# A change to a kernel

A Trainium2 kernel in raw Bass. Each change is traced through the code before it is run; then its result is given, and at the end why.

## The inputs

From the reference program:

~~~python
D_MODEL = 1024
BATCH = 1
SEQ = 1024
DEPTH = 1
DEC_BATCH = 8
DEC_SEQ = 4
PAST_LEN = 512
PAGE_SIZE = 128
HEAD_DIM = 64
MIX_W = D_MODEL
RW_W = MIX_W // 2
ATT_W = MIX_W - RW_W
RW_HEADS = RW_W // HEAD_DIM
ATT_HEADS = ATT_W // HEAD_DIM
IDX_HEADS = 4
IDX_DIM = 64
MAX_TOPK = 256
Q_BLOCK = 128
W_LORA = 64
A_LORA = 64
G_LORA = 128
GN_EPS = 64e-5
LN_EPS = 1e-5
D_FF = 11 * D_MODEL // 4
CONV_W = 3
NUM_BUCKETS = 32
MAX_DISTANCE = 128
DEEPNORM_ALPHA = (2 * DEPTH) ** 0.25
DEEPNORM_BETA = (8 * DEPTH) ** -0.25
SHIFT_COLS = 3 * RW_W + W_LORA + A_LORA + G_LORA
ATT_COLS = 3 * ATT_W + IDX_HEADS * IDX_DIM + IDX_DIM + IDX_HEADS
IN_COLS = SHIFT_COLS + ATT_COLS
kernel_name = 'rwkv7_dsa_hybrid_step'
~~~

The reference program's inputs, by name, type and shape:

~~~text
x_prompt: float32 [1, 1024, 1024]
x_sample: float32 [8, 4, 1024]
cache_k: float32 [1, 40, 128, 8, 64]
cache_v: float32 [1, 40, 128, 8, 64]
cache_kidx: float32 [1, 40, 128, 64]
page_table: int32 [8, 4]
state_wkv: float32 [1, 8, 8, 64, 64]
state_shift: float32 [1, 8, 1, 1792]
state_conv: float32 [1, 8, 2, 2816]
rel_bias: float32 [32, 8]
w_in: float32 [1, 1024, 3652]
shift_mu: float32 [1, 1792]
rw_w0: float32 [1, 512]
rw_w_up: float32 [1, 64, 512]
rw_a0: float32 [1, 512]
rw_a_up: float32 [1, 64, 512]
rw_g_up: float32 [1, 128, 512]
rw_k_k: float32 [1, 512]
rw_k_a: float32 [1, 512]
rw_r_k: float32 [1, 8, 64]
rw_gn_g: float32 [1, 512]
rw_gn_b: float32 [1, 512]
w_out: float32 [1, 1024, 1024]
ln1_g: float32 [1, 1024]
ln1_b: float32 [1, 1024]
ffn_w_up: float32 [1, 1024, 5632]
ffn_conv_w: float32 [1, 3, 2816]
ffn_conv_b: float32 [1, 2816]
ffn_w_down: float32 [1, 2816, 1024]
ln2_g: float32 [1, 1024]
ln2_b: float32 [1, 1024]
~~~

## The kernel

This version passes the check below. Parts that the changes do not touch are left out, as marked.

~~~python
import math
from contextlib import ExitStack
import numpy as np
import concourse.bass as bass
from concourse import mybir
F32 = mybir.dt.float32
F16 = mybir.dt.float16
I32 = mybir.dt.int32
U32 = mybir.dt.uint32
ALU = mybir.AluOpType
ACT = mybir.ActivationFunctionType
AX = mybir.AxisListType
P = 128
DM = 1024
T = 1024
NB, NT = 8, 4
NS = NB * NT
TOK = T + NS
KT = DM // P
D = 64
H = 8
HP = H // 2
TQ = T // P
IH = 4
PAST = 512
# ... lines 26 to 29 left out
FF = 2816
FT = FF // P
# ... lines 32 to 36 left out
SLAB = 256
XS, WSC = 16.0, 256.0
UN = 1.0 / (XS * WSC)
# ... lines 40 to 45 left out
MX0 = XT0 + KT * TOK
WR0 = MX0 + KT * TOK
NRING, NSTAGE = 4, 2
SW = KT * SLAB
WS0 = WR0 + NRING * SW
CO0 = WS0 + NSTAGE * SW
G0 = CO0 + 1700
END = 53200
SL_QI, SL_KI, SL_V, SL_Q, SL_K, SL_RW, SL_OUT = 0, 1, 2, 4, 6, 8, 15
SL_UP = SL_OUT + 4
SL_DN = SL_UP + FT
DN_G = (8, 8, 6)
NSLAB = SL_DN + 4 * len(DN_G)
def off(j):
    return P * j * (j + 1) // 2
class Banks:
    def __init__(self):
        self.names, self.by, self.nth = {}, [], []
    def add(self, name, by):
        assert name not in self.names
        self.names[name] = len(self.by)
        self.nth.append(self.by.count(by) + 1)
        self.by.append(by)
    def number(self, name):
        return self.names[name]
# ... lines 71 to 106 left out
def plan_banks():
    b = Banks()
    b.last_of_slab = {}
    def cols(slab, halves=(0, 1), by=("act", "act")):
        for m in halves:
            for n in range(3):
                b.add(("col", slab, m, n), by[m])
        b.last_of_slab[slab] = len(b.by) - 1
    def token_rows(slab, by, first=1, ahead=None):
# ... lines 116 to 120 left out
        b.last_of_slab[slab] = len(b.by) - 1
# ... lines 122 to 125 left out
    for n, (j, k0) in enumerate(INDEX_BLOCKS):
# ... lines 127 to 141 left out
    for kind, u in att_order():
# ... lines 143 to 238 left out
def ln1_order():
    steps = []
    for t in range(TQ + 1 + 2):
# ... lines 242 to 245 left out
        if t >= 2:
            steps.append(("t1", t - 2))
        if t == TQ:
            steps += [("up", (0, 0)), ("up", (1, 0))]
        if t == TQ + 1:
# ... lines 251 to 256 stand in the diff
    token_rows(SL_OUT, "dve", OUT_EARLY)
    token_rows(SL_OUT + 1, "dve")
    for kind, t in ln1_order():
        if kind == "t1":
# ... lines 261 to 266 left out
        for w in (SL_OUT + 2, SL_OUT + 3):
            b.add(("part", w) if kind == "part" else ("row", w, t), "dve")
            b.last_of_slab[w] = len(b.by) - 1
    for f in range(FT):
# ... lines 271 to 278 stand in the diff
            for pair in (0, TQ, *range(1, TQ // 2)):
                b.add(("dn", n, pair), "dve")
# ... lines 281 to 313 left out
CONST_AT, N_CONST = {}, 0
# ... lines 315 to 322 left out
    before, upto = j < t, j <= t
# ... lines 324 to 338 left out
RCONST_AT, N_RCONST = {}, 0
# ... lines 340 to 342 left out
def step_kernel(nc, i, o):
    ctx = ExitStack()
    with ctx:
        arena = ctx.enter_context(nc.sbuf_tensor("arena", [P, END], F32))
        banks = [ctx.enter_context(nc.psum_tensor(f"bank{n}", [P, 512], F32)) for n in range(8)]
        def sem(name):
            return ctx.enter_context(nc.semaphore(name))
        def words(at, *shape):
            n = int(np.prod(shape))
            a = arena[:, at:at + n]
            if len(shape) == 2:
                return a.rearrange("p (a b) -> p a b", b=shape[1])
            if len(shape) == 3:
                return a.rearrange("p (a b c) -> p a b c", b=shape[1], c=shape[2])
            if len(shape) == 4:
                return a.rearrange("p (a b c d) -> p a b c d", b=shape[1], c=shape[2], d=shape[3])
            return a
        def halves(at, *shape):
            n = int(np.prod(shape))
            a = arena[:, at:at + n // 2].bitcast(F16)
            if len(shape) == 2:
                return a.rearrange("p (a b) -> p a b", b=shape[1])
            return a
        XH, XL = halves(XT0, KT, TOK), halves(XT0 + KT * TOK // 2, KT, TOK)
        half = KT // 2 * TOK
        MXH = [halves(MX0 + q * half, KT // 2, TOK) for q in range(2)]
        MXL = [halves(MX0 + q * half + half // 2, KT // 2, TOK) for q in range(2)]
# ... lines 370 to 378 stand in the diff
            cursor[0] += int(np.prod(shape))
            assert cursor[0] <= G0
            return words(at, *shape)
        CON = const(N_CONST)
        def con(name, *shape):
            at, n = CONST_AT[name]
# ... lines 385 to 390 left out
        PAR = const(N_PAR)
        MU, W0, A0, KKP, KAP, RKP, GNG, GNB = (
            PAR[:, a:a + n] for a, n in ((0, 14), (14, 4), (18, 4), (22, 4), (26, 4), (30, 4), (34, 4), (38, 4)))
        CW = PAR[:, 42:42 + 4 * FT].rearrange("p (a f) -> p a f", a=4)
        SSH = PAR[:, 130:130 + RWT * NB].rearrange("p (a b) -> p a b", b=NB)
        SCV = PAR[:, 242:242 + FT * NB * 2].rearrange("p (a b) -> p a b", b=NB * 2)
# ... lines 397 to 401 left out
        SMALL = const(64)
        BITC = const(1)
        OMMU, W0H, A0H, KAPH, OMKAH, GNEPS = const(RWT), const(4), const(4), const(4), const(4), const(1)
        QT = words(G0, HP, TOK)
        KTT = words(G0 + HP * TOK, HP, TOK)
# ... lines 407 to 428 left out
        QIB = words(G0 + HP * TOK + NB // 2 * PAST, NB // 2, 2 * NT * IH)
# ... lines 430 to 440 left out
        SKB = [words(WR0 + q * SW, PG, HP, P) for q in range(4)]
        SVB = [words(WR0 + q * SW, PG, H * D) for q in range(4)]
        SP = words(WS0, 2, LS)
# ... lines 444 to 452 left out
        slab_in = [sem(f"slab_in{s}") for s in range(NSTAGE)]
        slab_hi, slab_scaled, slab_lo = sem("slab_hi"), sem("slab_scaled"), sem("slab_lo")
        filled = sem("filled")
        freed = {"act": sem("freed_by_act"), "dve": sem("freed_by_dve")}
# ... lines 457 to 480 left out
        plan = plan_banks()
        def bank(name):
            return banks[plan.number(name) % 8]
        def open_bank(pe, name):
            n = plan.number(name)
            if n >= 8:
                pe.wait_ge(freed[plan.by[n - 8]], plan.nth[n - 8])
            return banks[n % 8]
        def wait_job(eng, name):
            eng.wait_ge(filled, plan.number(name) + 1)
            return bank(name)
        def emptied(eng, name):
            n = plan.number(name)
            eng.wait_ge(freed[plan.by[n]], plan.nth[n])
        outs = [0]
        def out_dma(eng, dst, src):
            outs[0] += 1
            return eng.dma_start(dst, src).then_inc(outs_done, 16)
# ... lines 499 to 638 left out
        KS, RS, THA, SG = (region(HT) for _ in range(4))
# ... lines 640 to 649 left out
        VS, BE, GA = (region(HT) for _ in range(3))
# ... lines 651 to 1249 left out
        def rw_vector(dve, link):
# ... lines 1251 to 1483 left out
            def zmxl(_):
                dve.wait_ge(zfo_ready, 1)
                dve.wait_ge(zfo_hi, 1)
                dve.scalar_tensor_tensor(MXL[0][:, :, T:TOK], ZFO, XS, MXH[0][:, :, T:TOK], ALU.mult, ALU.subtract).then_inc(z_done, 1)
# ... lines 1488 to 1495 left out
        def rw_gpsimd(pool, split):
# ... lines 1497 to 1504 left out
            def level_products(i, l):
                if l <= 3:
                    pool.wait_ge(filled, plan.number(("p", i, l, 1)) + 1)
# ... lines 1508 to 1512 left out
            def zwt(_):
                emptied(pool, ("ztl", 0))
                pool.wait_ge(filled, plan.number(("zload", 0, HP - 1)) + 1)
# ... lines 1516 to 1518 left out
            def step(kind, *at):
                if kind in steps:
                    steps[kind](*at)
            return step
        X1 = words(G0, TQ + 1, DM)
# ... lines 1524 to 1542 stand in the diff
        conv_ready, silu_ready, cn_ready = sem("conv_ready"), sem("silu_ready"), sem("cn_ready")
        hh_ready, hl_ready = sem("hh_ready"), sem("hl_ready")
        dn_slab_used = sem("dn_slab_used")
        def sampled_up(a, first, n):
# ... lines 1547 to 1553 stand in the diff
        def late_sync(sp, load_slab):
            emptied(sp, ("y", NI - 1))
            sp.dma_start(X1[:, X1E:TQ, :], i["x"][P * X1E:T].rearrange("(t p) n -> p t n", p=P)).then_inc(resid_in, 16)
            sp.dma_start(X1[0:NS, TQ, :], i["x"][T:TOK]).then_inc(resid_in, 16)
            load_slab(SL_OUT + 2)
            sp.dma_start(LN1P.rearrange("p a b -> p (a b)"), i["ln1"].broadcast_to([P, 2 * DM])).then_inc(ln1_in, 16)
            load_slab(SL_OUT + 3)
            sp.wait_ge(wkv_out, 16 * HP)
            for w in range(SL_UP, SL_UP + 4):
                load_slab(w)
            for t in range(TQ + 1):
# ... lines 1565 to 1580 stand in the diff
                tn = P if t < TQ else NS
                sp.wait_ge(ln_done, TQ + 1 + n + 1)
                out_dma(sp, o["y"][P * t:P * t + tn], (Y2[:, t, :] if t < TQ else Y2S[0:NS]))
        def late_tensor(pe, mm, rows, cols, sample_part, sample_sum, token_rows, out_halves):
# ... lines 1585 to 1590 left out
            for kind, t in ln1_order():
# ... lines 1592 to 1609 left out
                for q in range(2):
                    b = open_bank(pe, ("t1", t, q))
                    for k in range(4):
                        last = nc.tensor.transpose(b[:, P * k:P * k + tn], X1[0:tn, t, P * (4 * q + k):P * (4 * q + k) + P],
# ... lines 1614 to 1625 stand in the diff
                r = w % NRING
                two = n < 3
                name, odd = (("dn", n, t // 2), t % 2) if two else (("dn", n, t), 0)
# ... lines 1629 to 1635 stand in the diff
                    last.then_inc(dn_slab_used, 1)
                if g == last_g and (odd or not two):
                    last.then_inc(filled, 1)
            def down_part(n, g):
                w, f0, kn = SL_DN + len(DN_G) * n + g, sum(DN_G[:g]), DN_G[g]
# ... lines 1641 to 1647 stand in the diff
                        last = mm(b[s, 0:SLAB], a, x[:, k, :], i < 4, i >= 3 * FT - 4)
                if g == last_g:
                    last.then_inc(filled, 1)
            def down_sum(n):
                emptied(pe, ("dp", n))
                b = open_bank(pe, ("dn", n, TQ))
                mm(b[0:NS, 0:SLAB], SUM4, PARTD[:, n % 2, :], True, True).then_inc(filled, 1)
            for n in range(3):
# ... lines 1656 to 1662 stand in the diff
                        if g == last_g and t == 1:
                            down_sum(n)
            pe.wait_ge(slab_lo, NSLAB)
            for g in range(len(DN_G)):
                down_part(3, g)
            for t in DOWN_TILES:
                if t == TQ:
                    down_sum(3)
# ... lines 1671 to 1676 stand in the diff
            for kind, t in ln1_order():
                if kind == "part":
                    continue
                if kind == "up":
                    f, n = t
                    b = wait_job(act, ("col", SL_UP + f, 0, n))
                    act.activation(UPB[:, f % 2, 2 + CH3 * n:2 + CH3 * n + CH3], b[:, 0:CH3], ACT.Copy, scale=UN).then_inc(freed["act"], 1)
                    continue
                tn = P if t < TQ else NS
                if kind == "row":
                    act.wait_ge(ln_var, t + 1)
                    act.activation(LNS[0:tn, 16:17], LNS[0:tn, 15:16], ACT.Sqrt).then_inc(ln_std, 1)
                    continue
                for q in range(2):
                    b = wait_job(act, ("t1", t, q))
# ... lines 1692 to 1699 stand in the diff
                    act.wait_ge(cn_ready, f - 1)
                u = UPB[:, f % 2, :]
                for n in range(2 if f < UP_EARLY else 0, 3):
                    b = wait_job(act, ("col", w, 0, n))
                    if n < 2:
                        act.activation(u[:, 2 + CH3 * n:2 + CH3 * n + CH3], b[:, 0:CH3], ACT.Copy,
                                       scale=UN).then_inc(freed["act"], 1)
                    else:
# ... lines 1708 to 1722 stand in the diff
                tn = P if t < TQ else NS
                act.wait_ge(ln_var, TQ + 1 + n + 1)
                act.activation(LNS[0:tn, 16:17], LNS[0:tn, 15:16], ACT.Sqrt).then_inc(ln_std, 1)
        def layer_norm(dve, link, x, done, par):
# ... lines 1727 to 1730 left out
            dve.tensor_scalar(LNS[0:tn, 15:16], LNS[0:tn, 13:14], 1.0, LN_EPS / ALPHA ** 2, ALU.mult, ALU.add).then_inc(ln_var, 1)
# ... lines 1732 to 1734 left out
            dve.scalar_tensor_tensor(x, x, LNS[0:tn, 17:18], par[0:tn, 1, :], ALU.mult, ALU.add).then_inc(ln_done, 1)
        def late_vector(dve, link):
            dve.wait_ge(resid_in, 16)
            def residual(n, t):
# ... lines 1739 to 1741 left out
                dve.scalar_tensor_tensor(x, b[0:tn, 0:SLAB], UN / ALPHA, x, ALU.mult, ALU.add).then_inc(freed["dve"], 1)
            def part(n):
                b = wait_job(dve, ("part", SL_OUT + n))
                if n >= 2:
                    dve.wait_ge(filled, plan.number(("row", SL_OUT + n - 2, TQ)) + 1)
                dve.tensor_copy(PARTO[:, n % 2, :], b[:, 0:SLAB]).then_inc(freed["dve"], 1)
# ... lines 1748 to 1755 left out
            for kind, t in ln1_order():
# ... lines 1757 to 1769 left out
                for q in range(2):
                    b = wait_job(dve, ("t1", t, q))
                    dve.wait_ge(x1_hi, 2 * t + q + 1)
                    s = (slice(None), slice(4 * q, 4 * q + 4), slice(P * t, P * t + tn))
# ... lines 1774 to 1780 stand in the diff
                link(dve.tensor_copy(sampled_up(u, 0, 2), SCV[:, f, :].rearrange("p (b x) -> p b x", x=2)))
# ... lines 1782 to 1792 stand in the diff
                for n in range(3):
                    b = wait_job(dve, ("col", w, 1, n))
                    c0 = CH3 * n
                    cn = CH3 if n < 2 else T - 2 * CH3
                    ins = dve.scalar_tensor_tensor(HF[:, f % 2, c0:c0 + cn], b[:, 0:cn], UN, SIL[:, c0:c0 + cn], ALU.mult, ALU.mult)
                    if n == 2:
                        ins = dve.scalar_tensor_tensor(HF[:, f % 2, T:TOK].rearrange("p (b t) -> p b t", t=NT),
# ... lines 1800 to 1809 stand in the diff
                c = slice(SLAB * n, SLAB * n + SLAB)
                b = wait_job(dve, ("dp", n))
                if n >= 2:
                    dve.wait_ge(filled, plan.number(("dn", n - 2, TQ)) + 1)
                dve.tensor_copy(PARTD[:, n % 2, :], b[:, 0:SLAB]).then_inc(freed["dve"], 1)
                for i, t in enumerate((0, TQ, *range(1, TQ // 2)) if n < 3 else DOWN_TILES):
# ... lines 1816 to 1822 left out
                    dve.scalar_tensor_tensor(x, src, UN / ALPHA, x, ALU.mult, ALU.add).then_inc(freed["dve"], 1)
                    if n == 3:
                        emptied(dve, ("dn", n, t))
                        layer_norm(dve, link, Y2[:, t, :] if t < TQ else Y2S[0:NS], TQ + 1 + i, LN2P)
# ... lines 1827 to 1845 stand in the diff
            late_sync(sp, load_slab)
        def stages_tensor(pe, mm, rows, cols, sample_part, sample_sum, token_rows, qk, transposes, values):
            def out_halves(w, ks, ts):
                r = w % NRING
                if ks[0] == 4:
                    pe.wait_ge(heads_lo, len(UNITS))
                    pe.wait_ge(aos_lo, 1)
                    pe.wait_ge(slab_lo, w + 1)
                for t in ts:
                    tn = P if t < TQ else NS
                    b = open_bank(pe, ("row", w, t)) if ks[0] == 4 else bank(("row", w, t))
                    for k in ks:
                        hi, lo = MXH[k // 4][:, k % 4, P * t:P * t + tn], MXL[k // 4][:, k % 4, P * t:P * t + tn]
# ... lines 1859 to 1877 left out
        def stages_vector(dve, rw, link):
            for step in rw_order():
                rw(*step)
            dve.sem_inc(mx_ready, 1)
# ... lines 1882 to 1900 left out
        def _(sp):
            def load_slab(w):
                if w >= NSTAGE:
                    sp.wait_ge(slab_hi, w - NSTAGE + 1)
                    sp.wait_ge(slab_lo, w - NSTAGE + 1)
                sp.dma_start(STG[w % NSTAGE], i["slabs"][w]).then_inc(slab_in[w % NSTAGE], 16)
# ... lines 1907 to 1958 left out
        def _(pe):
            def mm(out, lhsT, rhs, start, stop):
                return nc.tensor.matmul(out, lhsT, rhs, start=start, stop=stop, skip_group_check=True)
# ... lines 1962 to 1965 left out
            def sbias(k):
                k0, kn = ((0, PAST), (PAST, NS))[k]
# ... lines 1968 to 1979 left out
            def cols(w, ms=(0, 1), ns=range(3)):
                pe.wait_ge(slab_lo, w + 1)
                r = w % NRING
                for m in ms:
                    for n in ns:
                        b = open_bank(pe, ("col", w, m, n))
                        last = three(b[:, 0:CH3], [(WH[r][:, k, P * m:P * m + P], WL[r][:, k, P * m:P * m + P],
                                                    XH[:, k, CH3 * n:CH3 * n + CH3], XL[:, k, CH3 * n:CH3 * n + CH3])
                                                   for k in range(KT)], CH3)
                        last.then_inc(filled, 1)
# ... lines 1990 to 2019 left out
            xh, xl = (lambda k: XH[:, k, :]), (lambda k: XL[:, k, :])
# ... lines 2021 to 2124 left out
            def link(ins):
                chain[0] += 1
                ins.then_inc(act_chain, 1)
                act.wait_ge(act_chain, chain[0])
# ... lines 2129 to 2132 left out
            def split(w):
                s, r = w % NSTAGE, w % NRING
                act.wait_ge(slab_in[s], 16 * (w // NSTAGE + 1))
                if w >= NRING:
                    slab_free(act, w - NRING)
                act.activation(WH[r].rearrange("p a b -> p (a b)"), STG[s], ACT.Copy, scale=WSC).then_inc(slab_hi, 1)
                act.activation(STG[s], STG[s], ACT.Copy, scale=WSC).then_inc(slab_scaled, 1)
            rw_n = [0]
            def cols(w, dst, ms=(0, 1)):
                for m in ms:
                    for n in range(3):
                        b = wait_job(act, ("col", w, m, n))
                        if dst is None:
                            k = rw_n[0]
                            if k >= 4:
                                act.wait_ge(rwst_out[k % 4], 16 * (k // 4))
                            d = RWST[:, k % 4, :]
                            rw_n[0] += 1
                        else:
                            d = dst(m)[:, CH3 * n:CH3 * n + CH3]
                        act.activation(d, b[:, 0:CH3], ACT.Copy, scale=UN).then_inc(freed["act"], 1)
# ... lines 2154 to 2245 left out
        def _(dve):
            chain = [0]
            def link(ins):
                chain[0] += 1
                ins.then_inc(dve_chain, 1)
                dve.wait_ge(dve_chain, chain[0])
# ... lines 2252 to 2278 left out
            for (j, k0, kn) in IJ:
                for h in range(IH):
# ... lines 2281 to 2285 left out
                    else:
                        ins = dve.scalar_tensor_tensor(d, src, wt, d, ALU.mult, ALU.add)
# ... lines 2288 to 2309 left out
            def select(tiles):
                n = len(tiles)
                col = lambda k: SMALL[:, n * k:n * k + n]
# ... lines 2313 to 2363 left out
            for kind, u in att_order():
# ... lines 2365 to 2368 left out
                if kind == "lg":
# ... lines 2370 to 2374 left out
                    for qq in range(ps[-1][2] + 1):
                        for h2 in range(2):
                            r = 2 * u + h2
                            b = wait_job(dve, ("lg", j, 2 * hp + h2, qq))
                            for n, (k0, kn, q, c) in enumerate(ps):
                                if q == qq:
                                    m = MB[:, u % 2, h2, 0:kn] if n == 0 else IX[:, off(j) + k0:off(j) + k0 + kn]
                                    ins = dve.tensor_tensor_reduce(
# ... lines 2383 to 2416 left out
            def split(w):
                s, r = w % NSTAGE, w % NRING
                pool.wait_ge(slab_scaled, w + 1)
                pool.tensor_tensor(WL[r].rearrange("p a b -> p (a b)"), STG[s],
                                   WH[r].rearrange("p a b -> p (a b)"), ALU.subtract).then_inc(slab_lo, 1)
# ... lines 2422 to 2451 left out
def lay_out(v):
# ... lines 2453 to 2455 left out
    slab = lambda m: m.reshape(-1, P, m.shape[1]).transpose(1, 0, 2)
    w_in, up, down = w["w_in"][0], w["ffn_w_up"][0], w["ffn_w_down"][0]
    q0 = SHIFT
    k0, v0 = q0 + H * D, q0 + 2 * H * D
    qi0 = q0 + 3 * H * D
    ki0 = qi0 + IH * D
    slabs = np.zeros((NSLAB, P, KT, SLAB), np.float32)
    slabs[SL_QI] = slab(w_in[:, qi0:ki0])
# ... lines 2464 to 2467 left out
    for n in range(2):
        for s, c0 in ((SL_V, v0), (SL_Q, q0), (SL_K, k0)):
            slabs[s + n] = slab(w_in[:, c0 + SLAB * n:c0 + SLAB * n + SLAB])
    for n in range(7):
        slabs[SL_RW + n] = slab(w_in[:, SLAB * n:SLAB * n + SLAB])
# ... lines 2473 to 2480 stand in the diff
            slabs[SL_DN + len(DN_G) * n + g, :, 0:kn] = slab(down[P * k:P * (k + kn), SLAB * n:SLAB * n + SLAB])
            k += kn
    par = [tiles(w["shift_mu"][0]), tiles(w["rw_w0"][0]), tiles(w["rw_a0"][0]), tiles(w["rw_k_k"][0]), tiles(w["rw_k_a"][0]),
           tiles(w["rw_r_k"][0].reshape(-1)), tiles(w["rw_gn_g"][0]), tiles(w["rw_gn_b"][0])]
# ... lines 2485 to 2509 left out
    last = got["prw"].reshape(SHIFT, TOK)
# ... lines 2511 to 2518 left out
    return tuple(np.ascontiguousarray(a) for a in out)
def kernel(**inputs):
# ... lines 2521 to 2524 left out
    ins = {name: nc.dram_tensor(name, a.shape, mybir.dt.from_np(a.dtype), kind="ExternalInput").ap()
# ... lines 2526 to 2530 left out
~~~

## The check

Each version is built for the chip and then run in the instruction-level simulator with its race detector on. The run must end, and the outputs must be finite and agree with the reference within bounds. A version can fail by a data race, a semaphore race, a deadlock, NaN or inf, wrong values, a read of memory that it has not written, or a refusal by the build. The simulator fills memory that was never written with NaN and refuses most reads of bytes that still belong to an earlier tile. The race detector takes semaphore waits and drains, with what follows from them, as order. Queue order serves between TensorE's matmuls and transposes, except in the row-tile case below; on another engine it does not order a compute instruction's write after an earlier compute instruction's read, whatever the distance. It also counts as data races, when nothing orders them, two engines on one PSUM bank and 32-partition quadrant, reads included; two matmuls from different row tiles of one tiling mode into one bank and quadrant; and two Pool instructions in which different Q7 cores both read or both write the same 16 partitions, the cores being counted from each operand's start partition. A wait on an engine's compute instruction covers its earlier compute instructions. Most reads of SBUF or PSUM bytes last written under another tensor's name are refused, padding included.

## Change 1, to the kernel above

~~~diff
--- before.py
+++ after.py
@@ -251,6 +251,15 @@
             steps += [("up", (0, 1)), ("up", (1, 1))]
     return steps
 UP_EARLY = 2
+UP_PLAIN = 3
+TH2, TC = TOK // 2, TOK // 4
+HKEEP, HSPILL = 5, 11
+DOWN_ORDER = (*range(HKEEP), *range(HKEEP + HSPILL, FT), *range(HKEEP, HKEEP + HSPILL))
+UP_PRODUCTS = (("a", "x11"), ("d", "t3"), ("c", "t1"), ("b", "t2"), ("a", "x21"), ("d", "t4"), ("c", "x22"))
+UP_GROUPS = ((0, 2), (2, 4), (4, 6), (6, 7))
+UP_BANKS = (("b", "dve"), ("a", "act"), ("d", "dve"), ("c", "dve"))
+def h_slot(f):
+    return f + 6 if f < HKEEP else (f - HKEEP) % 6
 OUT_EARLY = 5
 DOWN_TILES = (0, TQ, *range(1, TQ))
 def late_banks(b, cols, token_rows):
@@ -271,8 +280,13 @@
         if f < UP_EARLY:
             b.add(("col", SL_UP + f, 0, 2), "act")
             cols(SL_UP + f, (1,), by=("act", "dve"))
+        elif f < UP_PLAIN:
+            cols(SL_UP + f, by=("act", "dve"))
         else:
-            cols(SL_UP + f, by=("act", "dve"))
+            for name, by in UP_BANKS:
+                for n in range(2):
+                    b.add((name + "up", f, n), by)
+            b.last_of_slab[SL_UP + f] = len(b.by) - 1
     for n in range(4):
         b.add(("dp", n), "dve")
         if n < 3:
@@ -370,9 +384,19 @@
         WH = [halves(WR0 + s * SW, KT, SLAB) for s in range(NRING)]
         WL = [halves(WR0 + s * SW + SW // 2, KT, SLAB) for s in range(NRING)]
         STG = [words(WS0 + s * SW, KT * SLAB) for s in range(NSTAGE)]
-        HB = [MX0 + TOK * f if f < 8 else G0 + TOK * (f - 8) for f in range(FT)]
+        UP0 = G0 + TOK * HSPILL
+        HB = [G0 + TOK * h_slot(f) for f in range(FT)]
         HH = [halves(HB[f], TOK) for f in range(FT)]
         HL = [halves(HB[f] + TOK // 2, TOK) for f in range(FT)]
+        HDA = [HB[f] if not 0 <= f - HKEEP < HSPILL else MX0 + TOK * (f - HKEEP) if f - HKEEP < 8 else UP0 + TOK * (f - HKEEP - 8)
+              for f in DOWN_ORDER]
+        HDH = [halves(a, TOK) for a in HDA]
+        HDL = [halves(a + TOK // 2, TOK) for a in HDA]
+        UWH = [halves(WR0 + 2 * SW * r, 7 * 512) for r in range(2)]
+        UWL = [halves(WR0 + 2 * SW * r + 7 * 256, 7 * 512) for r in range(2)]
+        TH = [halves(MX0 + 4 * TH2 * q, 4, TH2) for q in range(4)]
+        THL = [halves(MX0 + 4 * TH2 * q + 2 * TH2, 4, TH2) for q in range(4)]
+        TF = [words(G0 + 4 * TH2 * q, 4, TH2) for q in range(3)]
         cursor = [CO0]
         def const(*shape):
             at = cursor[0]
@@ -1524,19 +1548,27 @@
         LN1P = words(G0 + (TQ + 1) * DM, 2, DM)
         PARTO = words(G0 + (TQ + 3) * DM, 2, SLAB)
         UPW = 2 + T + NB * (NT + 2)
-        UP0 = G0 + TOK * (FT - 8)
-        UPB = words(UP0, 2, UPW)
-        T1 = words(UP0 + 2 * UPW, UPW)
-        SIL = words(UP0 + 3 * UPW, UPW)
-        HF = words(UP0 + 4 * UPW, 2, TOK)
-        CN = words(UP0 + 4 * UPW + 2 * TOK, FT, 2 * (NB + 1))
-        LNS = words(UP0 + 4 * UPW + 2 * TOK + FT * 2 * (NB + 1), 24)
+        UQ1, UQ7, UQ5, UQ = (words(UP0 + TH2 * k, TH2) for k in range(4))
+        US = words(UP0 + 4 * TH2, 3 * 512)
+        UB0 = UP0 + 4 * TH2 + 3 * 512
+        UPB = words(UB0, 2, UPW)
+        T1 = words(UB0 + 2 * UPW, UPW)
+        SIL = words(UB0 + 3 * UPW, UPW)
+        HF = words(UB0 + 4 * UPW, 2, TOK)
+        CN = words(UB0 + 4 * UPW + 2 * TOK, FT, 2 * (NB + 1))
+        LNS = words(UB0 + 4 * UPW + 2 * TOK + FT * 2 * (NB + 1), 24)
         Y2 = words(XT0, TQ, DM)
-        Y2S = words(UP0, DM)
-        LN2P = words(UP0 + DM, 2, DM)
-        PARTD = words(UP0 + 3 * DM, 2, SLAB)
-        assert (TQ + 3) * DM + 2 * SLAB <= UP0 - G0 and 3 * DM + 2 * SLAB <= END - UP0
+        Y2S = words(UB0, DM)
+        LN2P = words(UB0 + DM, 2, DM)
+        PARTD = words(UB0 + 3 * DM, 2, SLAB)
+        assert (TQ + 3) * DM + 2 * SLAB <= UB0 - G0 and 3 * DM + 2 * SLAB <= 4 * UPW
+        assert UB0 + 4 * UPW + 2 * TOK + FT * 2 * (NB + 1) + 24 <= END and (HSPILL - 8) * TOK <= UB0 - UP0
         x1d = nc.dram_tensor("x1d", [TOK, DM], F32, kind="Internal").ap()
+        hd = nc.dram_tensor("hd", [HSPILL, P, TOK], F32, kind="Internal").ap()
+        h_out, h_in, tp_chain = sem("h_out"), sem("h_in"), sem("tp_chain")
+        tf_ready, t3f_ready, t_hi, t3_hi, t_lo, t3_lo = (sem(n) for n in ("tf_ready", "t3f_ready", "t_hi", "t3_hi", "t_lo", "t3_lo"))
+        part_filled, part_read, q_ready, c22_ready = (sem(n) for n in ("part_filled", "part_read", "q_ready", "c22_ready"))
+        sums_ready, uw_hi, uw_lo, h_ready = (sem(n) for n in ("sums_ready", "uw_hi", "uw_lo", "h_ready"))
         resid_in, ln1_in, ln2_in = sem("resid_in"), sem("ln1_in"), sem("ln2_in")
         ln_var, ln_std, ln_done = sem("ln_var"), sem("ln_std"), sem("ln_done")
         x1_out, x1_hi = sem("x1_out"), sem("x1_hi")
@@ -1547,7 +1579,9 @@
             return a[:, T + 2:UPW].rearrange("p (b x) -> p b x", x=NT + 2)[:, :, first:first + n]
         def slab_free(act, w):
             k, g = divmod(w - SL_DN, len(DN_G))
-            if w < SL_DN or g == len(DN_G) - 1:
+            if SL_DN - NRING <= w < SL_DN:
+                act.wait_ge(filled, plan.last_of_slab[SL_DN - (2 if w % NRING < 2 else 1)] + 1)
+            elif w < SL_DN or g == len(DN_G) - 1:
                 act.wait_ge(filled, plan.last_of_slab[w] + 1)
             else:
                 act.wait_ge(dn_slab_used, (len(DN_G) - 1) * k + g + 1)
@@ -1565,16 +1599,29 @@
                 tn = P if t < TQ else NS
                 sp.wait_ge(ln_done, t + 1)
                 sp.dma_start(x1d[P * t:P * t + tn], X1[0:tn, t, :]).then_inc(x1_out, 16)
-            for w in range(SL_UP + 4, SL_DN + NRING):
+            for w in range(SL_UP + 4, SL_DN + 3):
+                f = w - SL_UP - 5
+                if 0 <= f - HKEEP < HSPILL:
+                    sp.wait_ge(hl_ready, f + 1)
+                    sp.dma_start(hd[f - HKEEP], arena[:, HB[f]:HB[f] + TOK]).then_inc(h_out, 16)
                 load_slab(w)
-            sp.wait_ge(cn_ready, FT)
-            out_dma(sp, o["conv"], CN)
+            def reload(f0, fn, at):
+                sp.dma_start(words(at, fn, TOK), hd[f0:f0 + fn].rearrange("f p n -> p f n")).then_inc(h_in, 16)
             sp.wait_ge(filled, plan.last_of_slab[SL_DN - 1] + 1)
+            sp.wait_ge(h_out, 16 * HSPILL)
+            reload(0, 5, MX0)
+            load_slab(SL_DN + 3)
+            reload(5, 3, MX0 + 5 * TOK)
+            sp.wait_ge(hl_ready, FT)
+            reload(8, HSPILL - 8, UP0)
             sp.wait_ge(x1_out, 16 * (TQ + 1))
-            sp.wait_ge(hl_ready, FT)
             sp.dma_start(Y2, x1d[0:T].rearrange("(t p) n -> p t n", p=P)).then_inc(resid_in, 16)
             sp.dma_start(Y2S[0:NS], x1d[T:TOK]).then_inc(resid_in, 16)
             sp.dma_start(LN2P.rearrange("p a b -> p (a b)"), i["ln2"].broadcast_to([P, 2 * DM])).then_inc(ln2_in, 16)
+            sp.wait_ge(cn_ready, FT)
+            out_dma(sp, o["conv"], CN)
+            for w in range(SL_DN + NRING, NSLAB):
+                load_slab(w)
             for w in range(SL_DN + NRING, NSLAB):
                 load_slab(w)
             for n, t in enumerate(DOWN_TILES):
@@ -1614,12 +1661,43 @@
                                                    IDN[0:tn, 0:tn])
                     last.then_inc(filled, 1)
             emptied(pe, ("t1", TQ, 1))
-            for f in range(FT):
+            for f in range(UP_PLAIN):
                 if f < UP_EARLY:
                     cols(SL_UP + f, (0,), (2,))
                     cols(SL_UP + f, (1,))
                 else:
                     cols(SL_UP + f)
+            moving = {"x11": (XH, XL, 0, 0), "x21": (XH, XL, 4, 0), "x22": (XH, XL, 4, TH2)}
+            for q in range(4):
+                moving[f"t{q + 1}"] = (TH[q], THL[q], 0, 0)
+            def up_products(f):
+                i = f - UP_PLAIN
+                wh, wl = UWH[f % 2], UWL[f % 2]
+                for c, (name, rhs) in enumerate(UP_PRODUCTS):
+                    xh, xl, k0, t0 = moving[rhs]
+                    if c in (0, 2, 4):
+                        pe.wait_ge(uw_lo, 3 * i + c // 2 + 1)
+                    if c == 6:
+                        pe.wait_ge(slab_lo, SL_UP + f + 1)
+                    if i == 0 and c == 1:
+                        pe.wait_ge(t3_lo, 1)
+                    if i == 0 and c in (2, 3, 5):
+                        pe.wait_ge(t_lo, (1, 2, None, 3)[c - 2])
+                    for n in range(2):
+                        if c < 4:
+                            b = open_bank(pe, (name + "up", f, n))
+                        else:
+                            b = bank((name + "up", f, n))
+                            pe.wait_ge(part_read, 6 * i + 2 * (c - 4) + n + 1)
+                        s = slice(t0 + TC * n, t0 + TC * n + TC)
+                        for k in range(4):
+                            w = slice(512 * c + P * k, 512 * c + P * k + P)
+                            mm(b[:, 0:TC], wh[:, w], xh[:, k0 + k, s], c < 4 and k == 0, False)
+                            mm(b[:, 0:TC], wh[:, w], xl[:, k0 + k, s], False, False)
+                            last = mm(b[:, 0:TC], wl[:, w], xh[:, k0 + k, s], False, k == 3)
+                        last.then_inc(part_filled if c < 3 else filled, 1)
+            for f in range(UP_PLAIN, FT):
+                up_products(f)
             last_g = len(DN_G) - 1
             def down(n, g, t):
                 w, f0, kn = SL_DN + len(DN_G) * n + g, sum(DN_G[:g]), DN_G[g]
@@ -1629,7 +1707,7 @@
                 b = open_bank(pe, name) if g == 0 and not odd else bank(name)
                 out = b[:, SLAB * odd:SLAB * odd + SLAB]
                 for k in range(kn):
-                    hi, lo = HH[f0 + k][:, P * t:P * t + P], HL[f0 + k][:, P * t:P * t + P]
+                    hi, lo = HDH[f0 + k][:, P * t:P * t + P], HDL[f0 + k][:, P * t:P * t + P]
                     for m, (a, x) in enumerate(((hi, WH[r]), (hi, WL[r]), (lo, WH[r]))):
                         last = mm(out, a, x[:, k, :], g == 0 and k == 0 and m == 0 and not odd, g == last_g and k == kn - 1 and m == 2)
                 if two and g < last_g and t == TQ - 1:
@@ -1641,7 +1719,7 @@
                 r = w % NRING
                 b = open_bank(pe, ("dp", n)) if g == 0 else bank(("dp", n))
                 for k in range(kn):
-                    hi, lo = HH[f0 + k][:, T:TOK], HL[f0 + k][:, T:TOK]
+                    hi, lo = HDH[f0 + k][:, T:TOK], HDL[f0 + k][:, T:TOK]
                     for m, (a, x) in enumerate(((hi, WH[r]), (hi, WL[r]), (lo, WH[r]))):
                         i = 3 * (f0 + k) + m
                         s = slice(NS * (i % 4), NS * (i % 4) + NS)
@@ -1656,7 +1734,11 @@
                 for g, kn in enumerate(DN_G):
                     pe.wait_ge(slab_lo, SL_DN + len(DN_G) * n + g + 1)
                     if n == 0:
-                        pe.wait_ge(hl_ready, sum(DN_G[:g]) + kn)
+                        mine = DOWN_ORDER[sum(DN_G[:g]):sum(DN_G[:g]) + kn]
+                        pe.wait_ge(hl_ready, max(mine) + 1)
+                        back = max((f - HKEEP for f in mine if 0 <= f - HKEEP < HSPILL), default=-1)
+                        if back >= 0:
+                            pe.wait_ge(h_in, 16 * (1 if back < 5 else 2 if back < 8 else 3))
                     down_part(n, g)
                     for t in range(TQ):
                         down(n, g, t)
@@ -1671,6 +1753,9 @@
                     continue
                 for g in range(len(DN_G)):
                     down(3, g, t)
+        def up_source(f, g):
+            st = STG[(SL_UP + f) % NSTAGE]
+            return (st[:, 0:1024], US[:, 0:1024], st[:, 1024:2048], US[:, 1024:1536])[g]
         def late_scalar(act, link, split):
             for w in (SL_OUT + 2, SL_OUT + 3, SL_UP, SL_UP + 1):
                 split(w)
@@ -1692,8 +1777,33 @@
                     act.activation(XH[:, 4 * q:4 * q + 4, P * t:P * t + tn],
                                    b.rearrange("p (k t) -> p k t", k=4)[:, :, 0:tn], ACT.Copy, scale=XS).then_inc(x1_hi, 1)
             split(SL_UP + 2)
-            split(SL_UP + 3)
-            for f in range(FT):
+            def token_hi(q):
+                act.wait_ge(t3f_ready if q == 2 else tf_ready, 1 if q == 2 else (1, 2, None, 3)[q])
+                act.activation(TH[q], TF[(0, 1, 2, 0)[q]], ACT.Copy).then_inc(t3_hi if q == 2 else t_hi, 1)
+            def up_scale(f):
+                w = SL_UP + f
+                act.wait_ge(slab_in[w % NSTAGE], 16 * (w // NSTAGE + 1))
+                act.activation(STG[w % NSTAGE], STG[w % NSTAGE], ACT.Copy, scale=WSC).then_inc(slab_scaled, 1)
+            def up_hi(f):
+                act.wait_ge(sums_ready, f - UP_PLAIN + 1)
+                for g, (c0, c1) in enumerate(UP_GROUPS):
+                    if f < UP_PLAIN + 2:
+                        act.wait_ge(filled, plan.last_of_slab[SL_UP + 2 * (f - UP_PLAIN)] + 1)
+                    elif g == 0:
+                        act.wait_ge(part_filled, 6 * (f - UP_PLAIN - 2) + 4)
+                    else:
+                        act.wait_ge(filled, plan.number(("bdc"[g - 1] + "up", f - 2, 1)) + 1)
+                    ins = act.activation(UWH[f % 2][:, 512 * c0:512 * c1], up_source(f, g), ACT.Copy)
+                    ins.then_inc(uw_hi if g < 3 else slab_hi, 1)
+            def up_silu(f):
+                act.wait_ge(conv_ready, f + 1)
+                act.activation(SIL[:, 0:UPW - 2], T1[:, 0:UPW - 2], ACT.Silu).then_inc(silu_ready, 1)
+            def up_hh(f):
+                act.wait_ge(h_ready, f - UP_PLAIN + 1)
+                if f >= HKEEP + 6:
+                    act.wait_ge(h_out, 16 * (f - HKEEP - 5))
+                act.activation(HH[f], HF[:, f % 2, :], ACT.Copy, scale=XS).then_inc(hh_ready, 1)
+            for f in range(UP_PLAIN):
                 w = SL_UP + f
                 if f >= 2:
                     act.wait_ge(conv_ready, f - 1)
@@ -1708,15 +1818,56 @@
                         act.activation(u[:, 2 + 2 * CH3:2 + T], b[:, 0:T - 2 * CH3], ACT.Copy, scale=UN)
                         act.activation(sampled_up(u, 2, NT), b[:, T - 2 * CH3:CH3].rearrange("p (b t) -> p b t", t=NT),
                                        ACT.Copy, scale=UN).then_inc(freed["act"], 1)
+                if f == 0:
+                    token_hi(0)
+                    token_hi(1)
+                    token_hi(2)
+                if f == 2:
+                    token_hi(3)
                 if f:
                     emptied(act, ("col", w - 1, 1, 2))
-                act.wait_ge(conv_ready, f + 1)
-                act.activation(SIL[:, 0:UPW - 2], T1[:, 0:UPW - 2], ACT.Silu).then_inc(silu_ready, 1)
+                up_silu(f)
                 emptied(act, ("col", w, 1, 2))
-                if f == 8:
+                if f == 0:
                     act.wait_ge(x1_out, 16 * (TQ + 1))
                 act.activation(HH[f], HF[:, f % 2, :], ACT.Copy, scale=XS).then_inc(hh_ready, 1)
-                split(w + NRING)
+                if f == 0:
+                    up_scale(UP_PLAIN)
+                if f == 1:
+                    up_hi(UP_PLAIN)
+                    up_scale(UP_PLAIN + 1)
+                if f == 2:
+                    up_hi(UP_PLAIN + 1)
+            for f in range(UP_PLAIN, FT):
+                i = f - UP_PLAIN
+                if i:
+                    act.wait_ge(q_ready, 2 * i)
+                for k, (name, dst) in enumerate((("a", UQ1), ("d", UQ7), ("c", UQ5))):
+                    if i and k == 1:
+                        act.wait_ge(c22_ready, i)
+                    for n in range(2):
+                        act.wait_ge(part_filled, 6 * i + 2 * k + n + 1)
+                        act.activation(dst[:, TC * n:TC * n + TC], bank((name + "up", f, n))[:, 0:TC], ACT.Copy,
+                                       scale=UN).then_inc(part_read, 1)
+                if f + 2 < FT:
+                    up_scale(f + 2)
+                if i:
+                    up_silu(f - 1)
+                act.wait_ge(hl_ready, f - 1)
+                for n in range(2):
+                    b = wait_job(act, ("aup", f, n))
+                    act.activation(HF[:, f % 2, TC * n:TC * n + TC], b[:, 0:TC], ACT.Copy, scale=UN).then_inc(freed["act"], 1)
+                if i:
+                    up_hh(f - 1)
+                if f + 2 < FT:
+                    up_hi(f + 2)
+                elif f + 2 == FT:
+                    split(SL_DN)
+            split(SL_DN + 1)
+            up_silu(FT - 1)
+            up_hh(FT - 1)
+            for w in range(SL_DN + 2, SL_DN + NRING):
+                split(w)
             for w in range(SL_DN + NRING, NSLAB):
                 split(w)
             for n, t in enumerate(DOWN_TILES):
@@ -1774,7 +1925,44 @@
                     dve.scalar_tensor_tensor(XL[s], b.rearrange("p (k t) -> p k t", k=4)[:, :, 0:tn], XS, XH[s],
                                              ALU.mult, ALU.subtract).then_inc(freed["dve"], 1)
             link(dve.memset(UPB[:, :, 0:2], 0.0))
-            for f in range(FT):
+            def token_sum(q, terms):
+                ins = dve.scalar_tensor_tensor(TF[q], terms[0][0], 1.0, terms[0][1], ALU.mult, ALU.subtract)
+                for x, op in terms[1:]:
+                    link(ins)
+                    ins = dve.scalar_tensor_tensor(TF[q], TF[q], 1.0, x, ALU.mult, op)
+                ins.then_inc(tf_ready, 1)
+            def token_lo(q, buf, n):
+                dve.wait_ge(t_hi, n)
+                dve.scalar_tensor_tensor(THL[q], TF[buf], 1.0, TH[q], ALU.mult, ALU.subtract).then_inc(t_lo, 1)
+            def up_sums(f):
+                w, st = SL_UP + f, STG[(SL_UP + f) % NSTAGE]
+                a11, a21, a12, a22 = (st[:, 512 * q:512 * q + 512] for q in range(4))
+                s1, s2, s4 = (US[:, 512 * q:512 * q + 512] for q in range(3))
+                dve.wait_ge(slab_scaled, w + 1)
+                if f > UP_PLAIN:
+                    dve.wait_ge(slab_lo, w)
+                link(dve.scalar_tensor_tensor(s1, a21, 1.0, a22, ALU.mult, ALU.add))
+                link(dve.scalar_tensor_tensor(s2, s1, 1.0, a11, ALU.mult, ALU.subtract))
+                dve.scalar_tensor_tensor(s4, a12, 1.0, s2, ALU.mult, ALU.subtract)
+                link(dve.scalar_tensor_tensor(a21, a11, 1.0, a21, ALU.mult, ALU.subtract))
+                dve.sem_inc(sums_ready, 1)
+            def up_conv(f):
+                u = UPB[:, f % 2, :]
+                link(dve.tensor_scalar(T1[:, 0:UPW - 2], u[:, 0:UPW - 2], CW[:, 0, f:f + 1], CW[:, 3, f:f + 1], ALU.mult, ALU.add))
+                link(dve.scalar_tensor_tensor(T1[:, 0:UPW - 2], u[:, 1:UPW - 1], CW[:, 1, f:f + 1], T1[:, 0:UPW - 2],
+                                              ALU.mult, ALU.add))
+                dve.scalar_tensor_tensor(T1[:, 0:UPW - 2], u[:, 2:UPW], CW[:, 2, f:f + 1], T1[:, 0:UPW - 2],
+                                         ALU.mult, ALU.add).then_inc(conv_ready, 1)
+            def up_hl(f):
+                dve.wait_ge(hh_ready, f + 1)
+                dve.scalar_tensor_tensor(HL[f], HF[:, f % 2, :], XS, HH[f], ALU.mult, ALU.subtract).then_inc(hl_ready, 1)
+            dve.wait_ge(x1_out, 16 * (TQ + 1))
+            emptied(dve, ("t1", TQ, 1))
+            quarter = lambda a, k, t: a[:, 4 * k:4 * k + 4, TH2 * t:TH2 * t + TH2]
+            token_sum(0, ((quarter(XH, 0, 1), quarter(XH, 0, 0)), (quarter(XL, 0, 1), ALU.add), (quarter(XL, 0, 0), ALU.subtract)))
+            dve.wait_ge(tf_ready, 1)
+            token_sum(1, ((quarter(XH, 1, 1), TF[0]), (quarter(XL, 1, 1), ALU.add)))
+            for f in range(UP_PLAIN):
                 w, u = SL_UP + f, UPB[:, f % 2, :]
                 if f >= 2:
                     dve.wait_ge(cn_ready, f - 1)
@@ -1782,11 +1970,7 @@
                 emptied(dve, ("col", w, 0, 2))
                 if f:
                     dve.wait_ge(silu_ready, f)
-                link(dve.tensor_scalar(T1[:, 0:UPW - 2], u[:, 0:UPW - 2], CW[:, 0, f:f + 1], CW[:, 3, f:f + 1], ALU.mult, ALU.add))
-                link(dve.scalar_tensor_tensor(T1[:, 0:UPW - 2], u[:, 1:UPW - 1], CW[:, 1, f:f + 1], T1[:, 0:UPW - 2],
-                                              ALU.mult, ALU.add))
-                dve.scalar_tensor_tensor(T1[:, 0:UPW - 2], u[:, 2:UPW], CW[:, 2, f:f + 1], T1[:, 0:UPW - 2],
-                                         ALU.mult, ALU.add).then_inc(conv_ready, 1)
+                up_conv(f)
                 dve.wait_ge(silu_ready, f + 1)
                 if f >= 2:
                     dve.wait_ge(hh_ready, f - 1)
@@ -1800,10 +1984,64 @@
                                                        b[:, cn:CH3].rearrange("p (b t) -> p b t", t=NT), UN,
                                                        sampled_up_shifted(SIL), ALU.mult, ALU.mult)
                     ins.then_inc(freed["dve"], 1)
-                dve.wait_ge(hh_ready, f + 1)
-                if f == 8:
-                    dve.wait_ge(x1_out, 16 * (TQ + 1))
-                dve.scalar_tensor_tensor(HL[f], HF[:, f % 2, :], XS, HH[f], ALU.mult, ALU.subtract).then_inc(hl_ready, 1)
+                up_hl(f)
+                if f == 0:
+                    token_lo(0, 0, 1)
+                    up_sums(UP_PLAIN)
+                if f == 1:
+                    token_lo(1, 1, 2)
+                    dve.wait_ge(t_lo, 2)
+                    token_sum(0, ((quarter(XH, 1, 0), TF[1]), (quarter(XL, 1, 0), ALU.add)))
+                    token_lo(3, 0, 3)
+                    up_sums(UP_PLAIN + 1)
+            def up_h(f):
+                dve.wait_ge(silu_ready, f + 1)
+                emptied(dve, ("cup", f, 1))
+                emptied(dve, ("aup", f, 1))
+                h = HF[:, f % 2, :]
+                dve.scalar_tensor_tensor(h[:, 0:T], SIL[:, 0:T], 1.0, h[:, 0:T], ALU.mult, ALU.mult)
+                hs = h[:, T:TOK].rearrange("p (b t) -> p b t", t=NT)
+                dve.scalar_tensor_tensor(hs, sampled_up_shifted(SIL), 1.0, hs, ALU.mult, ALU.mult).then_inc(h_ready, 1)
+            for f in range(UP_PLAIN, FT):
+                i, u = f - UP_PLAIN, UPB[:, f % 2, :]
+                dve.wait_ge(cn_ready, f - 1)
+                dve.tensor_copy(sampled_up(u, 0, 2), SCV[:, f, :].rearrange("p (b x) -> p b x", x=2))
+                if i:
+                    emptied(dve, ("cup", f - 1, 1))
+                for n in range(2):
+                    s = slice(TC * n, TC * n + TC)
+                    b = wait_job(dve, ("bup", f, n))
+                    dve.wait_ge(part_read, 6 * i + n + 1)
+                    dve.scalar_tensor_tensor(UQ[:, s], b[:, 0:TC], UN, UQ1[:, s], ALU.mult, ALU.add).then_inc(freed["dve"], 1)
+                emptied(dve, ("bup", f, 1))
+                dve.sem_inc(q_ready, 2)
+                dve.wait_ge(part_read, 6 * i + 6)
+                link(dve.scalar_tensor_tensor(UQ5, UQ5, 1.0, UQ, ALU.mult, ALU.add))
+                pn = T - TH2
+                dve.scalar_tensor_tensor(u[:, 2 + TH2:2 + T], UQ5[:, 0:pn], 1.0, UQ7[:, 0:pn], ALU.mult, ALU.add)
+                by_entry = lambda a: a[:, pn:TH2].rearrange("p (b t) -> p b t", t=NT)
+                dve.scalar_tensor_tensor(sampled_up(u, 2, NT), by_entry(UQ5), 1.0, by_entry(UQ7), ALU.mult,
+                                         ALU.add).then_inc(c22_ready, 1)
+                if i:
+                    up_h(f - 1)
+                if f + 2 < FT:
+                    up_sums(f + 2)
+                for n in range(2):
+                    b = wait_job(dve, ("dup", f, n))
+                    dve.scalar_tensor_tensor(u[:, 2 + TC * n:2 + TC * n + TC], b[:, 0:TC], UN, UQ[:, TC * n:TC * n + TC],
+                                             ALU.mult, ALU.add).then_inc(freed["dve"], 1)
+                if i:
+                    up_hl(f - 1)
+                for n in range(2):
+                    b = wait_job(dve, ("cup", f, n))
+                    c0 = TH2 + TC * n
+                    dve.scalar_tensor_tensor(HF[:, f % 2, c0:c0 + TC], b[:, 0:TC], UN, UQ[:, TC * n:TC * n + TC],
+                                             ALU.mult, ALU.add).then_inc(freed["dve"], 1)
+                emptied(dve, ("dup", f, 1))
+                dve.wait_ge(c22_ready, i + 1)
+                up_conv(f)
+            up_h(FT - 1)
+            up_hl(FT - 1)
             dve.wait_ge(resid_in, 16 * 5)
             dve.wait_ge(ln2_in, 16)
             for n in range(4):
@@ -1827,19 +2065,47 @@
         def sampled_up_shifted(a):
             return a[:, T + 2:UPW].rearrange("p (b x) -> p b x", x=NT + 2)[:, :, 0:NT]
         def late_gpsimd(pool, split):
+            chain = [0]
+            def pool_link(ins):
+                chain[0] += 1
+                ins.then_inc(tp_chain, 1)
+                pool.wait_ge(tp_chain, chain[0])
             split(SL_OUT + 2)
             split(SL_OUT + 3)
             split(SL_UP)
             split(SL_UP + 1)
             split(SL_UP + 2)
-            split(SL_UP + 3)
+            pool.wait_ge(x1_out, 16 * (TQ + 1))
+            emptied(pool, ("t1", TQ, 1))
+            quarter = lambda a, k, t: a[:, 4 * k:4 * k + 4, TH2 * t:TH2 * t + TH2]
+            pool_link(pool.tensor_tensor(TF[2], quarter(XH, 1, 1), quarter(XH, 0, 1), ALU.subtract))
+            pool_link(pool.tensor_tensor(TF[2], TF[2], quarter(XL, 1, 1), ALU.add))
+            pool.tensor_tensor(TF[2], TF[2], quarter(XL, 0, 1), ALU.subtract).then_inc(t3f_ready, 1)
+            def up_lo(f):
+                for g, (c0, c1) in enumerate(UP_GROUPS):
+                    if g < 3:
+                        pool.wait_ge(uw_hi, 3 * (f - UP_PLAIN) + g + 1)
+                    else:
+                        pool.wait_ge(slab_hi, SL_UP + f + 1)
+                    s = slice(512 * c0, 512 * c1)
+                    pool.tensor_tensor(UWL[f % 2][:, s], up_source(f, g), UWH[f % 2][:, s],
+                                       ALU.subtract).then_inc(uw_lo if g < 3 else slab_lo, 1)
             for f in range(FT):
                 u = UPB[:, f % 2, :]
-                emptied(pool, ("col", SL_UP + f, 0, 2))
+                if f < UP_PLAIN:
+                    emptied(pool, ("col", SL_UP + f, 0, 2))
+                else:
+                    pool.wait_ge(c22_ready, f - UP_PLAIN + 1)
                 pool.tensor_copy(CN[:, f, 0:2], u[:, T:T + 2])
                 pool.tensor_copy(CN[:, f, 2:].rearrange("p (b x) -> p b x", x=2), sampled_up(u, NT, 2)).then_inc(cn_ready, 1)
-                split(SL_UP + f + NRING)
-            for w in range(SL_DN + NRING, NSLAB):
+                if f == 0:
+                    pool.wait_ge(t3_hi, 1)
+                    pool.tensor_tensor(THL[2], TF[2], TH[2], ALU.subtract).then_inc(t3_lo, 1)
+                if 0 < f < FT - 2:
+                    up_lo(f + 2)
+                if f == FT - 2:
+                    split(SL_DN)
+            for w in range(SL_DN + 1, NSLAB):
                 split(w)
         def stages_sync(sp, load_slab):
             rw_sync(sp, load_slab)
@@ -2473,8 +2739,13 @@
     for n in range(4):
         slabs[SL_OUT + n] = slab(w["w_out"][0][:, SLAB * n:SLAB * n + SLAB])
     for f in range(FT):
-        slabs[SL_UP + f, :, :, 0:P] = slab(up[:, P * f:P * f + P])
-        slabs[SL_UP + f, :, :, P:SLAB] = slab(up[:, FF + P * f:FF + P * f + P])
+        conv, lin = slab(up[:, P * f:P * f + P]), slab(up[:, FF + P * f:FF + P * f + P])
+        if f < UP_PLAIN:
+            slabs[SL_UP + f, :, :, 0:P], slabs[SL_UP + f, :, :, P:SLAB] = conv, lin
+        else:
+            quarters = np.stack([lin[:, 0:4], conv[:, 0:4], lin[:, 4:8], conv[:, 4:8]], 1)
+            slabs[SL_UP + f] = quarters.reshape(P, KT, SLAB)
+    down = np.concatenate([down[P * f:P * f + P] for f in DOWN_ORDER])
     for n in range(4):
         k = 0
         for g, kn in enumerate(DN_G):
~~~

### Trace

1. Hunks in order.
 - Constants: UP_PLAIN=3, TH2=528, TC=264, HKEEP=5, HSPILL=11, DOWN_ORDER, the product list, UP_BANKS.
 - late_banks: eight banks per up slab from f=3.
 - Buffers: h slots at G0, UP0=G0+11616, HDA/HDH/HDL, UWH/UWL in the weight ring, TH/THL in MX0, TF at G0.
 - UB0=UP0+3648; Y2S, LN2P and PARTD move to it. DRAM tensor hd and new semaphores appear.
 - slab_free: new case for slabs 37..40.
 - late_sync: spills to hd, reloads, moved waits, and the loop over later slabs.
 - late_tensor: up_products. down and down_part read HDH/HDL and wait on h_in.
 - late_scalar, late_vector, late_gpsimd: token sums, weight sums and quarter assembly.
 - lay_out: quartered up slabs and permuted down rows.

2. Constants and banks. SL_UP=19, FT=22, so SL_DN=41; with twelve down slabs NSLAB=53 and NRING+SL_DN=45. Banks are added b, a, d, c, two each, and `filled` is incremented for c=3 (b), 4 (a), 5 (d), 6 (c). The numbering and the increments agree. The DVE/ACT owners match the readers: ACT frees aup, DVE frees b, d and c.

3. Are h slots reused safely? f=5..10 take slots 0..5, f=11 takes slot 0 again. `act.wait_ge(h_out, 16 * (f - HKEEP - 5))` gives 16 at f=11 (spill of f=5 landed), 96 at f=16 (slot 5, last held by f=10), 176 at f=21. Spills are issued one after another on one semaphore, so several might be in flight, but each is preceded by an hl_ready wait. At f=16 the count 96 is reachable only with six DMAs; whether a seventh spill, of f=11, could already add to it is settled by its wait `hl_ready >= 12`, which does not wait for earlier spills. However f=11's and later values are produced by ACT only after the earlier h_out waits, for example hh of f=12 needs 32. The spill of f=11 needs hh 11, which needed 16. For ACT's wait at f=16, spills up to f=15 need only hl_ready 16, so extra increments are possible if the sixth spill is slow. The pacing is loose: a spill is issued about one trip per f, and the wait comes six trips after it. The spill of f=11 could in principle share the count, a possible semaphore suspicion. Between spills SP also waits in load_slab, but on slab_hi and slab_lo, not on h_out. This stays a possible, not certain, weakness.

4. Ring reuse. UWH[1] covers rings 2 and 3, UWH[0] rings 0 and 1. up_hi(3) waits for slab 19's last bank, up_hi(4) for slab 21's; slabs 18..21 are then all consumed. A buffer needs 3584 words of 4096. For split(41), slab_free sees 37, `w % NRING < 2`, and waits for slab 39 (f=20, UWH[0]); 38 and 39 wait for slab 40, and 40 waits for 39. All match the ring halves.

5. Does the up loop deadlock? At f=3 PE needs uw_lo 1, t_lo and t3_lo; ACT issues token_hi at f=0 and f=2, DVE token_lo at f=0 and f=1, Pool t3_lo at f=0. At a middle trip f=10, i=7: ACT waits q_ready 14 and c22_ready 7, given by DVE in trip 9. PE's c=4 waits part_read 43 and 44, given by ACT at the trip's head. DVE waits cn_ready 9 (Pool trip 8) and part_read 48. DVE's up_sums(12) waits slab_lo 31, which is Pool's up_lo(11) in trip 9. ACT's hl_ready 9 is DVE trip 9. SP loads slab 31 after hl_ready 8, from trip 8. At f=20 ACT's split(41) needs slab_in of slab 41 and filled of f=20. No cycle is found.

6. Shared buffers. UQ is rewritten after `emptied(dve, ("cup", f - 1, 1))`; UQ1 after q_ready; UQ7 and UQ5 after c22_ready. T1 is rewritten by up_conv(f) after up_h(f-1) waited silu_ready f. TF overlies X1, and both DVE and Pool wait x1_out and the last t1 bank. These close.

7. Does Y2S/LN2P at UB0 overwrite UPB while Pool still reads it, now that the cn_ready wait follows those DMAs? SP has already run `load_slab(SL_DN + 3)`, w=44, waiting slab_lo 43. That is Pool's split(42), after its whole CN loop, so Pool's reads are covered. hl_ready FT covers DVE and ACT. The reload to UP0 takes 3*1056=3168 words of the 3648 before UB0, so UB0 is untouched. This closes.

8. Down order. DOWN_ORDER has 5+6+11=22 entries. The first group of eight needs f=0..4 and 16..18, all resident; group two needs 19..21 and f=5..9, back=4, h_in 16; the last group f=10..15, back=10, h_in 48. lay_out permutes `down` the same way. Fine.

9. late_sync's tail. After the conv output the added lines are `for w in range(SL_DN + NRING, NSLAB):` / `load_slab(w)`, and the unchanged next two lines are the same loop again. The hunk header's 29 new lines include both. So slabs 45..52 are loaded, then 45..52 a second time.

10. First loop by hand: w=51 waits slab_hi and slab_lo >= 50 and writes STG[1]; w=52 waits >= 51 and writes STG[0]. Those waits prove slabs 0..50 are finished with. Nothing here waits for slab 51 or 52.
 Second loop: w=45 waits slab_hi and slab_lo >= 44, already true. It starts a DMA into STG[45 % 2] = STG[1] at once, the stage that holds slab 51. w=46 waits >= 45, also true, and writes STG[0], slab 52's stage. Even the last repeated w=52 waits only for 51. All eight go out without a pause.

11. Is anything left to order 45's second write against slab 51? ACT's split(51) reads STG[1], scales it in place, and Pool reads it for WL; SP waits for none of these before the repeat. The first DMA of 51 has no wait from SP either. The Trainium skill's page on DMA says that two DMAs through the same engine are not ordered and that the completion semaphore is the ordering available. Hence DMA 51 against DMA 45 again is an unordered write pair, and DMA 45 against ACT and Pool on STG[1] is an unordered write against reads and writes. The repeats 47, 49, 51 on STG[1] also collide with one another, on every schedule.

12. The same repeat touches slab_in. Slabs 1, 3, ..., 51 bring slab_in[1] to 16*26=416, which ACT's split(51) awaits. The repeat of 45 increments the same semaphore while 51 may still be landing, so the wait can be met by a mixture. That is a second, dependent fault. The consumers do not hang, since counts only exceed what is awaited. Values of slabs 51 and 52 may also be wrong, but the collision precedes them.

13. Weighing. The up rewrite closes in the checks above apart from the loose h_out count. The certain fault is the duplicated loading loop: the repeated DMAs rewrite both staging buffers while slabs 51 and 52 are in them. Conflicting accesses to STG are there on every schedule; the mixed slab_in count is the runner-up, then wrong values. The forecast is a data race on the staging slots.

Verdict before the run: it fails with a data race (chance of passing: 4 in 100).

### Result

The version failed with a semaphore race.

~~~text
SemaphoreRace: PE (I-14990) waits for semaphore $206 h_in >= 16, which can be met by SP (I-1335) (incremented it to 16) and also by SP (I-1341) (incremented it to 48): on hardware the wait may pass after either.
~~~

## Trying a fix

PE's wait of 16 on `h_in`, for `DOWN_ORDER`'s second group (back=4), is meant for `reload(0, 5, MX0)`, SP I-1335. The later reloads bring `h_in` to 32 and 48; I-1341 is `reload(8, HSPILL - 8, UP0)`. SP waits for slabs and `hl_ready` between them, never for `h_in`, so their increments may land before the first reload is complete. The change added this sharing. One SP wait for 16 before the second reload orders both later ones after the first, and needs no new semaphore; PE's other wait is for all 48. The spills share `h_out` too; as a precaution each spill is made to wait for its predecessors. Separately, steps 9 to 11 found the repeated slab loop, which also goes.

~~~diff
--- before.py
+++ after.py
@@ -1603,4 +1603,6 @@
                 f = w - SL_UP - 5
                 if 0 <= f - HKEEP < HSPILL:
+                    if f > HKEEP:
+                        sp.wait_ge(h_out, 16 * (f - HKEEP))
                     sp.wait_ge(hl_ready, f + 1)
                     sp.dma_start(hd[f - HKEEP], arena[:, HB[f]:HB[f] + TOK]).then_inc(h_out, 16)
@@ -1612,4 +1614,5 @@
             reload(0, 5, MX0)
             load_slab(SL_DN + 3)
+            sp.wait_ge(h_in, 16)
             reload(5, 3, MX0 + 5 * TOK)
             sp.wait_ge(hl_ready, FT)
@@ -1621,6 +1624,4 @@
             sp.wait_ge(cn_ready, FT)
             out_dma(sp, o["conv"], CN)
-            for w in range(SL_DN + NRING, NSLAB):
-                load_slab(w)
             for w in range(SL_DN + NRING, NSLAB):
                 load_slab(w)
~~~

Every increment beyond an awaited `h_in` or `h_out` count now follows the increments counted. The new SP waits name only DMAs already issued, with exactly their totals, so they cannot deadlock. Slabs 45 to 52 load once. No buffer or semaphore is added. The remaining risk is a fault elsewhere in the large rewrite that the first message hid, or one in the left-out lines. Chance of passing: 83 in 100.

The patched version passed the check.

The pass confirms the three hunks together, on the simulator and not on a chip; none was tested alone. The `h_in` fault is cured, and the slab loop now runs once. The `h_out` wait orders the spills on a shared count that no message had named. The patch gives up the overlap of the first reload with the later two, and of the spills with one another. `SP I-1335` and `I-1341` were matched to lines by the counts of 16 and 48 and by the distance of six instructions between the first and the third reload; their absolute numbers rest on left-out lines.

## Why change 1 failed

The rule is the race detector's: an increment that a wait did not count is safe if it is ordered after that wait or after the increments counted. The Trainium skill's DMA page warns likewise of two DMAs in flight on one semaphore. Before the change no h block left SBUF, and `hl_ready` covered PE's reads. A chip could feed PE stale bytes from MX0 (not run).

The trace in hindsight. Step 8 failed. It worked out "back=4, h_in 16" and "h_in 48", then wrote "Fine" after checking only which f belongs to which group. It assumed that 16 means the first reload. Step 12 used the right reasoning for `slab_in` and never took it back to `h_in`.

The duplicated loop of steps 9 to 12 is really in the diff, and its unordered rewriting of STG follows from the code. The message does not report it, and the patched version drops one copy. Step 13 ranked it first although the second loop starts only after w=52 is issued, which waits for `slab_lo` 51; PE's `h_in` wait belongs to n=0 and comes well before.

Step 3 came close with `h_out` but left it "a possible, not certain, weakness". The spill of f=6 is ordered neither after ACT's wait for 16 nor after the spill of f=5, yet all of ACT's `h_out` waits come before PE's `h_in` wait and none was reported, so this is not shown to be a fault. No message named it; the patched version orders the spills.

To carry over. When a change puts several DMAs on one semaphore and a consumer waits for a partial count, check that every increment which the wait does not count is ordered after that wait or after the increments it counts. An issuer's wait between the DMAs gives that order; a separate semaphore for each DMA removes the sharing. Having found one fault, compare where each suspect falls in the run before ranking them.
